# A change to a kernel

A Trainium2 kernel in raw Bass. Each change is traced through the code before it is run; then its result is given, and at the end why.

## The inputs

From the reference program:

~~~python
D_MODEL = 2048
BATCH = 1
SEQ = 256
DEPTH = 1
DEC_BATCH = 8
DEC_SEQ = 1
PAST_LEN = 2048
PAGE_SIZE = 128
HEAD_DIM = 64
ATT_W = D_MODEL // 4
RWKV_W = (3 * D_MODEL) // 8
CONV_W = D_MODEL - ATT_W - RWKV_W
ATT_HEADS = ATT_W // HEAD_DIM
RWKV_HEADS = RWKV_W // HEAD_DIM
W_LORA = 64
A_LORA = 64
G_LORA = 128
RWKV_PROJ = 3 * RWKV_W + W_LORA + A_LORA + G_LORA
MIX_PROJ = 3 * ATT_W + RWKV_PROJ + 3 * CONV_W
D_FF = ((8 * D_MODEL) // 3 + 255) // 256 * 256
CONV_K = 3
DILATION_GROUPS = ((128, 1), (512, 4), (2048, 16))
SWA_BUF = 2048
NORM_EPS = 1e-6
RWKV_GN_EPS = 64e-5
kernel_name = "hybrid_rwkv7_dilated_swa_shortconv_step"
~~~

The reference program's inputs, by name, type and shape:

~~~text
x_prompt: float32 [1, 256, 2048]
x_sample: float32 [8, 1, 2048]
cache_swa_k: float32 [1, 8, 2048, 8, 64]
cache_swa_v: float32 [1, 8, 2048, 8, 64]
state_wkv: float32 [1, 8, 12, 64, 64]
state_shift: float32 [1, 8, 2560]
state_conv: float32 [1, 8, 2, 768]
ffn1_norm: float32 [1, 2048]
ffn1_w_gate: float32 [1, 2048, 5632]
ffn1_w_up: float32 [1, 2048, 5632]
ffn1_w_down: float32 [1, 5632, 2048]
mix_norm: float32 [1, 2048]
w_in: float32 [1, 2048, 6400]
q_norm: float32 [1, 64]
k_norm: float32 [1, 64]
rwkv_mu: float32 [1, 2560]
rwkv_w0: float32 [1, 768]
rwkv_w2: float32 [1, 64, 768]
rwkv_a0: float32 [1, 768]
rwkv_a2: float32 [1, 64, 768]
rwkv_g2: float32 [1, 128, 768]
rwkv_k_k: float32 [1, 768]
rwkv_k_a: float32 [1, 768]
rwkv_r_k: float32 [1, 12, 64]
rwkv_ln_w: float32 [1, 768]
rwkv_ln_b: float32 [1, 768]
conv_w: float32 [1, 3, 768]
conv_b: float32 [1, 768]
w_out: float32 [1, 2048, 2048]
ffn2_norm: float32 [1, 2048]
ffn2_w_gate: float32 [1, 2048, 5632]
ffn2_w_up: float32 [1, 2048, 5632]
ffn2_w_down: float32 [1, 5632, 2048]
~~~

## The kernel

This version passes the check below. Parts that the changes do not touch are left out, as marked.

~~~python
from contextlib import ExitStack
import numpy as np
import concourse.bass as bass
from concourse import mybir
F32 = mybir.dt.float32
F32R = mybir.dt.float32r
BF16 = mybir.dt.bfloat16
U32 = mybir.dt.uint32
ACT = mybir.ActivationFunctionType
ALU = mybir.AluOpType
AX = mybir.AxisListType
P = 128
# ... lines 13 to 17 left out
N = T + NB
KT = D // P
FT = FF // P
MT = MIX // P
CK = 4
CW = 2 * P
RING = 4
RW = 768
RT = RW // P
H = 12
C = 64
# ... lines 29 to 34 left out
GU_PER, DN_PER, IN_PER, OUT_PER = 8, 12, 4, 4
GU1 = 0
DN1 = GU1 + GU_PER * FT // 2
IN = DN1 + DN_PER * KT // 2
OUT_K0 = (0, 12, 4, 8)
OUT = IN + IN_PER * MT // 2
GU2 = OUT + OUT_PER * KT // 2
# ... lines 42 to 44 left out
VA = dict(ffn1=0, mix=16, ffn2=32, mu=48)
# ... lines 46 to 48 left out
def tables():
# ... lines 50 to 63 left out
    for s in (1, 2, 4, 8, 16, 32):
        up = (r // s % 2 == 0) & (c // s == r // s + 1)
        lo = (c // s % 2 == 0) & (r // s == c // s + 1)
        m += [up, lo]
# ... lines 68 to 86 left out
def build(nc, t, o):
    ctx = ExitStack()
    base = 16512
    def at(name, shape, dt, off):
        return nc.alloc_sbuf_tensor_at(name, shape, dt, offset=base + off)
    raw = at("raw", [P, RING, CK, CW], F32, 0)
    wH = at("wH", [P, RING, CK, CW], F32R, 16384)
    wL = at("wL", [P, RING, CK, CW], F32R, 32768)
# ... lines 95 to 123 left out
    mixH = at("mixH", [P, KT, N], F32R, M0)
    mixL = at("mixL", [P, KT, N], F32R, M0 + 16896)
    A0 = M0
    PB = M0 + 40128
    pj = at("pj", [P, MT, N], F32, PB)
# ... lines 129 to 140 left out
    kb = [at("kb0", [P, 3, 512], F32, A0 + 23552),
          at("kb1", [P, 3, 512], F32, PB + 30 * N * 4 - 12288),
          at("kb2", [P, 3, 512], F32, PB + 30 * N * 4 - 6144)]
# ... lines 144 to 162 left out
    G = RT * N * 4
    F0 = PB + 32 * N * 4
    L0 = F0 + G
    aT = at("aT", [P, RT, N], F32, 32768 + G)
    bT = at("bT", [P, RT, N], F32, PB + G)
    ksq = at("ksq", [P, RT, N], F32, PB + G)
    gg = at("gg", [P, RT, N], F32, M0 + 21120)
    bv = at("bv", [P, RT, N], F32, M0 + 33792)
    sw = at("sw", [P, RT, N], F32, L0)
    aa = at("aa", [P, RT, N], F32, L0 + G)
    kk = at("kk", [P, RT, N], F32, L0 + 2 * G)
    lc = at("lc", [P, RT, N], F32, L0 + 3 * G)
    kf = at("kf", [P, RT, N], F32, 0)
    rd = at("rd", [P, RT, N], F32, 16384 - G)
    gr = at("gr", [P, RT, N], F32, 32768)
    lora = at("lora", [P, 2, RW], F32, M0 + 4224)
    dif = at("dif", [P, 2, N], F32, E0 + 6144)
    dif24 = at("dif24", [P, 2, N], F32, E0 + 12544)
    rst = at("rst", [P, T], F32, E0 + 12544)
    hd = at("hd", [P, 22], F32, E0 + 14656)
    hs0 = at("hs0", [H, RW], F32, A0 + 29696)
    hs = at("hs", [H, RW], F32, M0 + 5760)
    hn = at("hn", [H, N], F32, E0 + 13568)
    pvs = at("pvs", [P, 4, NB], F32, E0 + 8256)
    picked = at("picked", [P, 96], F32, E0 + 7712)
    omk = at("omk", [P, RT], F32, K0 + 5248)
    S1 = at("S1", [96, C, C], F32, 16384)
    S2 = at("S2", [96, C, C], F32, 32768)
    sT = at("sT", [96, 3, P], F32, M0 + 4224)
    sv = at("sv", [96, 6, C], F32, PB + 30 * N * 4)
    ycat = at("ycat", [96, 2, C], F32, PB + 30 * N * 4 + 1536)
    cm = at("cm", [P, 16, C], F32, E0 + 8448)
    HB = H * C * 4
    bk = at("bk", [P, RT, 2, 4 * C], F32, L0)
    inner = at("inner", [P, 11 * H, C], F32, L0 + 4 * HB)
    zz = at("zz", [P, 2 * H, C], F32, M0 + 33792)
    early = at("early", [P, 2 * H, C], F32, PB + G)
    last_uv = at("last_uv", [P, H, C], F32, E0 + 4224)
    def inner_slots(*ks):
        return [inner[:, k * H:k * H + H, :] for k in ks]
    Zq = Wq = [zz[:, n * H:n * H + H, :] for n in range(2)]
    FQ_AT, TOKA_AT = (3, 4), (1, 2)
    Aak = Fq = inner_slots(*FQ_AT)
    toka = inner_slots(*TOKA_AT)
    Xq = [m.rearrange("p (i t) c -> p i t c", t=2) for m in inner_slots(7, 8)]
    Aq = inner_slots(0, 6)
    Qq = inner_slots(9, 10)
    UV = [early[:, 0:H, :], early[:, H:2 * H, :]] + inner_slots(5) + [last_uv[:]]
    AR_AT, KB_AT = (7, 0, 3, 4), (8, 10, 6, 9)
    AR, KB = inner_slots(*AR_AT), inner_slots(*KB_AT)
    states = [inner[:, k:k + RT, :] for k in (H, H + RT, 2 * H)] + [ST[:]]
    lr = at("lr", [P, 2, RT, 2 * C], F32, PB)
    LR = [lr[:, 0], lr[:, 1], inner_slots(KB_AT[0])[0].rearrange("p (i w) c -> p i (w c)", w=2)]
# ... lines 216 to 225 stand in the diff
    ps = ctx.enter_context(nc.psum_tensor("ps", [P, 8, 512], F32))
    sems = {}
    def S(name):
        if name not in sems:
            sems[name] = ctx.enter_context(nc.semaphore(name))
        return sems[name]
    q_dram = nc.dram_tensor("q_rows", (4 * NB, P), F32, kind="Internal").ap()
    s_dram = nc.dram_tensor("wkv_rows", (6 * 48, P), F32, kind="Internal").ap()
    block = ctx.enter_context(nc.Block())
    def w_view(name):
        return t[name][0].rearrange("(kt p) f -> p kt f", p=P)
    views = {n: w_view(n) for n in ("ffn1_w_gate", "ffn1_w_up", "ffn1_w_down", "w_in", "w_out",
                                    "ffn2_w_gate", "ffn2_w_up", "ffn2_w_down")}
    def number(first, per, i, k):
        return i * per + (first + k)
    def load(sp, view, k0, nk, pair, first, per, i, k, fresh=False):
        if not fresh:
            sp.wait_ge(S("tail_made"), number(first, per, i, k) - RING + 1)
        sp.dma_start(raw[:, k % RING, 0:nk, :], view[:, k0:k0 + nk, bass.ds(pair * CW, CW)]
                     ).then_inc(S(f"landed{k % RING}"), 16)
    def head(act, nk, first, per, i, k, fresh=False):
        act.wait_ge(S(f"landed{k % RING}"), i * (16 * (per // RING)) + 16 * (first // RING + k // RING + 1))
        if not fresh:
# ... lines 249 to 278 stand in the diff
                                wH[:, k % RING, 0:nk, :].bitcast(F32), ALU.subtract
                                ).then_inc(S("tail_made"), 1)
    def products(pe, vH, vL, k0, nk, bank, start, stop, first, per, i, k):
        pe.wait_ge(S("tail_made"), number(first, per, i, k) + 1)
        for q in range(nk):
            for half in range(2):
                cols = slice(half * P, half * P + P)
                out = ps[:, bank + half, 0:N][:, ::-1]
                high, low = vH[:, k0 + q, :][:, ::-1], vL[:, k0 + q, :][:, ::-1]
                a, b = start and q == 0, stop and q == nk - 1
                nc.tensor.matmul(out, wH[:, k % RING, q, cols], high, start=a, stop=False)
                nc.tensor.matmul(out, wH[:, k % RING, q, cols], low, start=False, stop=False)
                last = nc.tensor.matmul(out, wL[:, k % RING, q, cols], high, start=False, stop=b)
        last.then_inc(S("chunk_used"), 1)
    def two(ap):
        return ap[:].unsqueeze(1).broadcast_to([P, 2, N])
    def early(q):
        return isinstance(q, int) and q < 2
    def squares_and_heads(act, w, q, slot):
        squares(act, w, q, slot)
        x_heads(act, w, q)
    def squares(act, w, q, slot):
        act.wait_ge(S("x_ready"), 8 * w + 1 + q)
        if w or not early(q):
            act.wait_ge(S("squares_added"), 8 * w - 1 + q)
        nc.scalar.activation(sq[:, slot, :, :], xr[:, bass.ds(q * 2, 2), :], ACT.Square
                             ).then_inc(S("squares_made"), 1)
    def x_heads(act, w, q):
        act.wait_ge(S("x_ready"), 8 * w + 1 + q)
        for e in range(2):
            nc.scalar.activation(xH[:, bass.ds(q * 2 + e, 1), :], xr[:, bass.ds(q * 2 + e, 1), :], ACT.Copy,
                                 scale=vcol[:, 0, bass.ds(q * 2 + (16 * w + e), 1)]
                                 ).then_inc(S("x_head"), 1)
    def x_tails(dve, w, q):
        dve.wait_ge(S("x_head"), 16 * w + 2 + q * 2)
        for e in range(2):
            nc.vector.scalar_tensor_tensor(
                xL[:, bass.ds(q * 2 + e, 1), :], xr[:, bass.ds(q * 2 + e, 1), :],
# ... lines 317 to 319 left out
    def x_add(dve, w, q, bank, factor, used):
        dve.wait_ge(S("chunk_used"), used)
# ... lines 322 to 341 left out
    def gate_scale(dve, u, first, p):
        dve.wait_ge(S("chunk_used"), first + 4 + p * GU_PER)
# ... lines 344 to 347 left out
    def hidden(dve, u, first, p):
        dve.wait_ge(S("chunk_used"), first + GU_PER + p * GU_PER)
# ... lines 350 to 353 left out
    def hidden_head(act, u, p):
        act.wait_ge(S("hidden_made"), FT // 2 * u + 1 + p)
        nc.scalar.activation(hH[:, bass.ds(p * 2, 2), :], hf[:], ACT.Copy).then_inc(S("hidden_head"), 1)
# ... lines 357 to 361 left out
    def sp_ffn(sp, u, gu, dn, name):
        def step(i, first=0):
            for k in range(first, GU_PER):
                load(sp, views[name + ("_w_gate" if k < 4 else "_w_up")], CK * (k % 4), CK, i, gu, GU_PER, i, k)
# ... lines 366 to 392 left out
    def sp_in(sp):
        for lo, hi, shift in ((0, 6, 0), (6, 15, 10), (15, 16, 0), (16, 22, -7), (22, 25, -16)):
            with sp.Fori(lo, hi) as i:
                for k in range(4):
                    load(sp, views["w_in"], CK * k, CK, i + shift, IN, IN_PER, i, k)
    def sp_out(sp):
        sp.wait_ge(S("decayed"), 3)
        for k in range(4):
            if k == 2:
                sp.wait_ge(S("transitions_out"), 3)
            load(sp, views["w_out"], OUT_K0[k], CK, 0, OUT, OUT_PER, 0, k)
        with sp.Fori(1, KT // 2) as i:
            for k in range(4):
                load(sp, views["w_out"], OUT_K0[k], CK, i, OUT, OUT_PER, i, k)
    def act_ffn(act, u, gu, dn):
        def gate_up(i, first_pair):
            for k in range(RING if first_pair and u == 0 else 0, 5):
# ... lines 410 to 412 left out
                head(act, CK, gu, GU_PER, i, k)
# ... lines 414 to 417 left out
            for k in range(5, GU_PER):
# ... lines 419 to 421 left out
                head(act, CK, gu, GU_PER, i, k)
# ... lines 423 to 451 left out
    def stage_y(act, q, slot):
# ... lines 453 to 455 left out
        nc.scalar.activation(yst[:, slot, :, :], ps[:, 2 * slot, :].rearrange("p (b c) -> p b c", b=2), ACT.Copy
                             ).then_inc(S("y_staged"), 1)
        nc.scalar.activation(yss[:, slot, :], ps[0:NB, 2 * slot + 1, 0:CW], ACT.Copy).then_inc(S("y_staged"), 1)
    def act_in(act):
        for k in range(4):
            head(act, CK, IN, IN_PER, 0, k)
        squares_and_heads(act, 1, KT // 2 - 1, 1)
        for k in range(4):
            head(act, CK, IN + 4, IN_PER, 0, k)
        norm_root(act, 1)
        for k in range(4):
            head(act, CK, IN + 8, IN_PER, 0, k)
# ... lines 468 to 484 left out
        for i in range(3, MT // 2):
            for k in range(4):
                head(act, CK, IN, IN_PER, i, k)
            for part in beside.get(i, []):
                part()
    def act_out(act):
        def pair(i, jj):
            for k in range(4):
                if isinstance(i, int) and i == 0:
                    act.wait_ge(S("sample_state_out"), 16 * (k + 1))
                head(act, CK, OUT + 4 * jj, 8, i, k)
# ... lines 496 to 500 left out
    def dve_ffn(dve, u, gu, dn):
        def gate_up(i, first_pair):
            for k in range(RING if first_pair and u == 0 else 0, 4):
                tail(dve, CK, gu, GU_PER, i, k)
# ... lines 505 to 508 left out
            tail(dve, CK, gu, GU_PER, i, 4)
# ... lines 510 to 513 left out
            for k in range(5, GU_PER):
                tail(dve, CK, gu, GU_PER, i, k)
# ... lines 516 to 547 left out
    def y_add(dve, q, slot, used):
        dve.wait_ge(S("chunk_used"), used)
# ... lines 550 to 558 left out
    def project(dve, q, bank):
        dve.wait_ge(S("chunk_used"), IN + IN_PER + q * IN_PER)
# ... lines 561 to 563 left out
    def dve_in(dve):
        for k in range(4):
            tail(dve, CK, IN, IN_PER, 0, k)
        x_add(dve, 1, KT // 2 - 1, 6, 0.5, IN)
        x_tails(dve, 1, KT // 2 - 1)
        for k in range(4):
            tail(dve, CK, IN + 4, IN_PER, 0, k)
        norm_reciprocal(dve, 1)
        project(dve, 0, 0)
        for k in range(4):
            tail(dve, CK, IN + 8, IN_PER, 0, k)
# ... lines 575 to 600 left out
        for i in range(3, MT // 2):
            for k in range(4):
                tail(dve, CK, IN, IN_PER, i, k)
# ... lines 604 to 608 left out
    def dve_out(dve):
        def pair(i, jj):
            for k in range(4):
                tail(dve, CK, OUT + 4 * jj, 8, i, k)
            x_add(dve, 2, i * 2 + (jj - 1), 6 - 2 * jj, 1.0, OUT + 4 * jj + i * 8)
# ... lines 614 to 618 left out
    def pe_ffn(pe, u, gu, dn):
        w = 2 * u
        def gate_up(i, first_pair):
            for k in range(GU_PER):
# ... lines 623 to 628 left out
                products(pe, xH, xL, CK * (k % 4), CK, 0 if k < 4 else 2, k % 4 == 0, k % 4 == 3,
# ... lines 630 to 668 left out
    def pe_in(pe):
        for k in range(4):
            pe.wait_ge(S("x_tail"), 16 + 4 * (k + 1))
            products(pe, xH, xL, CK * k, CK, 0, k == 0, k == 3, IN, IN_PER, 0, k)
        norm_sum(pe, 1)
        for k in range(4):
            products(pe, xH, xL, CK * k, CK, 2, k == 0, k == 3, IN + 4, IN_PER, 0, k)
        for k in range(4):
            if k == 0:
                pe.wait_ge(S("projected"), 1)
            products(pe, xH, xL, CK * k, CK, 0, k == 0, k == 3, IN + 8, IN_PER, 0, k)
        beside = {
            6: [lambda: pe_vectors(pe)],
            7: [lambda: pe_head_sums(pe, 0)],
            8: [lambda: pe_head_sums(pe, 1)],
            9: [lambda: pe_token_major(pe)],
            10: [lambda: pe_sample_rows(pe)],
            11: [lambda: pe_scores(pe, 0)],
            12: [lambda: pe_scores(pe, 1)],
            16: [lambda: pe_turn_probs(pe, 0)],
            17: [lambda: pe_turn_probs(pe, 1)],
            18: [lambda: pe_values(pe)],
            19: [lambda: pe_turn_key_scores(pe), lambda: pe_turn_state_rows(pe)],
            21: [lambda: pe_turn_sample_probs(pe)],
            22: [lambda: pe_sample_values(pe, 0)],
            23: [lambda: pe_collect_values(pe, 0), lambda: pe_sample_values(pe, 1), lambda: pe_key_sums(pe),
                 lambda: pe_gate(pe, (0, 1))],
            24: [lambda: pe_gate(pe, (8, 9, 10, 11))],
        }
        for i in range(3, MT // 2):
            pe.wait_ge(S("projected"), i - 1)
            for k in range(4):
                products(pe, xH, xL, CK * k, CK, 2 * (i % 2), k == 0, k == 3, IN, IN_PER, i, k)
                if i == 24 and k < 3:
                    pe_gate(pe, (2 * k + 2, 2 * k + 3))
            for part in beside.get(i, []):
                part()
    def pe_out(pe):
        def pair(i, jj):
            if not (isinstance(i, int) and i == 0):
# ... lines 709 to 717 stand in the diff
                pair(i, jj)
    def pool_squares(pool, w):
        def add(q, slot):
            pool.wait_ge(S("squares_made"), 8 * w + 1 + q)
            pool.wait_ge(S("squares_added"), 8 * w + q)
            nc.gpsimd.tensor_tensor(acc[:], acc[:], sq[:, slot, :, :], ALU.add).then_inc(S("squares_added"), 1)
        pool.wait_ge(S("squares_made"), 8 * w + 1)
        nc.gpsimd.tensor_copy(acc[:], sq[:, 0, :, :]).then_inc(S("squares_added"), 1)
        add(1, 1)
        with pool.Fori(1, 4) as i:
            for jj in range(2):
                add(i * 2 + jj, jj)
    def row_view(name, width=None):
        return t[name][0].rearrange("(r c) -> r c", c=P)
    def act_start(act):
        for name, r, n in (("ffn1_norm", "ffn1", 16), ("mix_norm", "mix", 16), ("ffn2_norm", "ffn2", 16),
                           ("rwkv_mu", "mu", 20)):
            act.dma_start(vrowa[VA[r]:VA[r] + n, :], row_view(name)).then_inc(S("base_in"), 16)
        act.wait_ge(S("constants_set"), 3)
        nc.scalar.activation(sd[:, 0:1], ep, ACT.Square)
        act.wait_ge(S("vectors_a_set"), 1)
        for k in range(RING):
            x_heads(act, 0, 2 * k)
            x_heads(act, 0, 2 * k + 1)
            head(act, CK, GU1, GU_PER, 0, k, fresh=True)
    X_IN = ("x_in", "x_in1", "x_in2", "x_in3")
    def sp_start(sp):
        xp = t["x_prompt"][0].rearrange("(b p) f -> p b f", p=P)
        sp.dma_start(cb[:], t["c_base"]).then_inc(S("base_in"), 16)
        sp.dma_start(xsin[:], t["x_sample"].rearrange("b s f -> (b s) f")).then_inc(S("x_in"), 16)
        for k in range(RING):
            cols = slice(k * CK * P, (k + 1) * CK * P)
            sp.dma_start(xin[:, :, cols], xp[:, :, cols]).then_inc(S(X_IN[k]), 16)
            load(sp, views["ffn1_w_gate"], CK * k, CK, 0, GU1, GU_PER, 0, k, fresh=True)
    def pool_start(pool):
        nc.gpsimd.memset(ones[:], 1.0).then_inc(S("constants_set"), 1)
        nc.gpsimd.memset(ep, EPS).then_inc(S("constants_set"), 1)
# ... lines 755 to 792 left out
    def dve_start(dve):
# ... lines 794 to 802 left out
        for k in range(RING):
# ... lines 804 to 809 left out
            tail(dve, CK, GU1, GU_PER, 0, k)
# ... lines 811 to 850 left out
    def act_split_conv(act):
        act.wait_ge(S("conv_made"), 1)
        nc.scalar.activation(mixH[:, 10:16, :], pu, ACT.Copy).then_inc(S("conv_head"), 1)
    def act_shift(act):
        act.wait_ge(S("shift_turned"), 1)
        nc.scalar.activation(zoT[:], ps[0:60, 4, 0:P], ACT.Copy).then_inc(S("state_rows"), 1)
        nc.scalar.activation(so[0:120, 0, :], ps[0:120, 4, P:T], ACT.Copy).then_inc(S("state_rows"), 1)
        nc.scalar.activation(so[0:60, 1, :], ps[0:60, 4, T:384], ACT.Copy).then_inc(S("state_rows"), 1)
# ... lines 859 to 900 left out
    def mix(dve, q, d, cols):
        v, j, s = nc.vector, 2 * column_pair(q) - 12, seat(q)
        for i in range(2):
            v.scalar_tensor_tensor(pj[:, s + i, cols], d[:, i, cols], mu(j + i), pj[:, s + i, cols], ALU.mult, ALU.add
                                   ).then_inc(S("mixed"), 1)
    def dve_token_shift(dve, steps):
        v = nc.vector
        for q in steps:
# ... lines 909 to 920 left out
            mix(dve, q, dif, slice(0, N))
    def dve_last_samples(dve):
# ... lines 923 to 929 left out
        mix(dve, q, dif, slice(T, N))
    def dve_last_tokens(dve):
# ... lines 932 to 940 left out
        mix(dve, q, dif24, slice(0, T))
    def dve_split_conv(dve):
# ... lines 943 to 945 left out
        v.tensor_tensor(mixL[:, 10:16, :], pu, mixH[:, 10:16, :].bitcast(F32), ALU.subtract
# ... lines 947 to 972 left out
    def pe_scores(pe, g):
        if g == 0:
            pe.wait_ge(S("sample_rows"), 1)
        for h in range(4 * g, 4 * g + 4):
            f = slice(h % 2 * C, h % 2 * C + C)
# ... lines 978 to 991 left out
    def pe_values(pe):
        pe.wait_ge(S("probs_v"), 4)
        pe.wait_ge(S("probs_a"), 4)
        for h in range(8):
            out = ps[h % 2 * C:h % 2 * C + C, 4 + h // 2, 0:T]
            d = slice(h * C, h * C + C)
# ... lines 998 to 1021 left out
    def pe_sample_values(pe, n):
# ... lines 1023 to 1027 left out
        for g in range(3):
            for b in TRIPLES[n]:
                rows = slice(b % 3 * 32, b % 3 * 32 + 32)
# ... lines 1031 to 1040 left out
    def act_sample_values(act, n):
# ... lines 1042 to 1046 left out
        nc.scalar.activation(vm[0:32 * k, n % 2, :], ps[0:32 * k, 4, :], ACT.Copy).then_inc(S("values_out"), 1)
# ... lines 1048 to 1054 left out
    def act_kv(act):
        act.wait_ge(S("kv_turned"), 1)
        nc.scalar.activation(kv[:], ps[:, 4:8, :], ACT.Copy).then_inc(S("kv_rows"), 1)
    def act_exp(act, b):
        if b == 0:
            act.wait_ge(S("score_max"), 1)
        cols = slice(P, 384) if b else slice(0, P)
        for h in range(8):
            nc.scalar.activation(sc[:, h, cols], sc[:, h, cols], ACT.Exp, bias=am[:, 16 + b * 8 + h:17 + b * 8 + h],
                                 scale=0.125).then_inc(S("exp_made"), 1)
    def act_probs(act, g):
        for h in (4 * g + 1, 4 * g + 3):
            act.wait_ge(S("probs_turned"), h + 1)
            nc.scalar.activation(sc[:, h, :], ps[:, 4 + h % 4, 0:384], ACT.Copy).then_inc(S("probs_a"), 1)
    def act_attended(act):
        act.wait_ge(S("attended"), 1)
        nc.scalar.activation(pq[:, :, 0:T], ps[:, 4:8, 0:T], ACT.Copy).then_inc(S("attend_out"), 1)
# ... lines 1072 to 1093 left out
    def act_keep_picked(act):
        act.wait_ge(S("values_collected"), 3)
        act.wait_ge(S("mixed"), 20)
        nc.scalar.activation(picked[:, 0:32], ps[:, 5, 0:32], ACT.Copy).then_inc(S("values_out"), 1)
        nc.scalar.activation(picked[:, 32:96], ps[:, 5, 64:128], ACT.Copy).then_inc(S("values_out"), 1)
    def act_split_attention(act):
        nc.scalar.activation(mixH[:, 0:4, 0:T], pq[:, :, 0:T], ACT.Copy).then_inc(S("attention_head"), 1)
    def act_split_samples(act):
        act.wait_ge(S("sample_out"), 2)
        nc.scalar.activation(mixH[:, 0:4, T:N], osm[:, 32:64].rearrange("p (b j) -> p j b", b=NB), ACT.Copy
# ... lines 1104 to 1138 left out
    def dve_probs(dve, b):
        v = nc.vector
        w = T if b else P
        cols = slice(P, 384) if b else slice(0, P)
        dve.wait_ge(S("exp_made"), 8 * b + 8)
        mult = catt[:, 384:768][:, cols].unsqueeze(1).broadcast_to([P, 8, w])
        link(v.tensor_tensor(sc[:, :, cols], sc[:, :, cols], mult, ALU.mult), dve)
        link(v.tensor_reduce(am[:, 32 + 8 * b:40 + 8 * b], sc[:, :, cols], AX.X, ALU.add), dve)
        link(v.reciprocal(am[:, 48 + 8 * b:56 + 8 * b], am[:, 32 + 8 * b:40 + 8 * b]), dve)
        v.tensor_tensor(sc[:, :, cols], sc[:, :, cols], spread(am[:, 48 + 8 * b:56 + 8 * b], w), ALU.mult
# ... lines 1149 to 1187 left out
    def dve_sample_out(dve):
# ... lines 1189 to 1193 left out
        for a in range(2):
            f = slice(a * C, a * C + C)
            v.tensor_tensor(oo[f, :], picked[f, 32:96].rearrange("p (m a) -> p m a", a=2)[:, :, a], osf[f, :], ALU.add
                            ).then_inc(S("sample_out"), 1)
    def dve_split_attention(dve):
        dve.wait_ge(S("gains_spread"), 1)
        dve.wait_ge(S("attention_head"), 1)
        nc.vector.tensor_tensor(mixL[:, 0:4, 0:T], pq[:, :, 0:T], mixH[:, 0:4, 0:T].bitcast(F32), ALU.subtract
                                ).then_inc(S("attention_split"), 1)
    def dve_split_samples(dve):
        dve.wait_ge(S("attention_head"), 2)
        dve.wait_ge(S("sample_out"), 2)
        nc.vector.tensor_tensor(mixL[:, 0:4, T:N], osm[:, 32:64].rearrange("p (b j) -> p j b", b=NB),
                                mixH[:, 0:4, T:N].bitcast(F32), ALU.subtract).then_inc(S("attention_split"), 1)
    def pool_attention(pool):
# ... lines 1209 to 1264 left out
        pool.wait_ge(S("chunk_used"), OUT)
# ... lines 1266 to 1270 left out
    def pool_rwkv(pool):
# ... lines 1272 to 1281 left out
        pool.wait_ge(S("grams_made"), 6)
# ... lines 1283 to 1308 left out
        for k in range(4):
            rows = slice(k * 16, k * 16 + 16)
# ... lines 1311 to 1318 left out
            if k:
                pool.wait_ge(S("sample_state_out"), 16 * k)
            pool.dma_start(o[9][0].rearrange("b h v k -> (b h) v k")[:, rows, :], S1[:, rows, :]
                           ).then_inc(S("sample_state_out"), 16)
        pool.wait_ge(S("sample_state_out"), 64)
        pool.wait_ge(S("final_state"), 1)
        for a in range(2):
            pool.dma_start(o[4][0, 0].rearrange("(j a) v k -> a v j k", a=2)[a], wkT[:, :, a * C:a * C + C]
# ... lines 1327 to 1338 left out
    def pe_gate(pe, ms):
        for m in ms:
# ... lines 1341 to 1353 left out
            cols = slice(j * P, j * P + P)
            if m < 12:
                a, b = lora[HALF[m % 2], 0, cols], pj[HALF[m % 2], 30, :]
            else:
                a, b = lora[:, 1, cols], pj[:, 31, :]
# ... lines 1359 to 1392 left out
    def turn_tokens(pe, src, half, first):
        for j in range(RT):
            last = nc.tensor.transpose(ps[:, first + j // 3, j % 3 * P:j % 3 * P + P],
                                       src[:, j, half * P:half * P + P], ident)
# ... lines 1397 to 1409 left out
    def act_gate(act, ms):
        for m in ms:
# ... lines 1412 to 1420 left out
            else:
                ins = nc.scalar.activation(gg[:, j, :], src, ACT.Copy)
            ins.then_inc(S("gates_out"), 1)
    def act_gates(act):
# ... lines 1425 to 1441 left out
        ex(sT[:].rearrange("p q c -> p (q c)"), ps[0:96, 5, 0:384], ACT.Copy).then_inc(S("vectors_staged"), 1)
# ... lines 1443 to 1447 left out
        def stage(n):
            act.wait_ge(S("tokens_turned"), n + 1)
            first = (6, 4)[n]
            for cp in range(2):
                ex(UV[2 * n + cp][HALF[cp]].rearrange("p (b h) c -> p b (h c)", b=2),
                   ps[HALF[cp], first:first + 2, 0:384], ACT.Copy).then_inc(S("tokens_staged"), 1)
        def readers(n):
            act.wait_ge(S("tokens_turned"), n + 3)
            ex(toka[n].rearrange("p (b h) c -> p b (h c)", b=2), ps[:, 2 * n:2 * n + 2, 0:384], ACT.Copy
# ... lines 1457 to 1467 left out
    def identity(m):
        nc.scalar.activation(m[:], cm[:, 0, :].unsqueeze(1).broadcast_to([P, H, C]), ACT.Copy
# ... lines 1470 to 1534 left out
    def dve_bonus(dve):
# ... lines 1536 to 1538 left out
        ins.then_inc(S("bonus_made"), 1)
    SU, IU, SL = 1, 2, 3
    LEVELS = 5
    HALF = (slice(0, C), slice(C, P))
# ... lines 1543 to 1558 left out
    def threes(m, rows=slice(0, P)):
# ... lines 1560 to 1562 left out
    def chunk(n):
        return slice(n * C, n * C + C)
# ... lines 1565 to 1576 left out
    def pe_gram(pe, left, right, n, first):
# ... lines 1578 to 1580 left out
        last.then_inc(S("grams_made"), 1)
    def pe_inverse(pe):
# ... lines 1583 to 1594 left out
        with pe.Fori(0, LEVELS) as lv:
            for n in range(2):
                pe.wait_ge(S("grams_out"), n + 3)
                pe.wait_ge(S("z_level"), lv * 2 + (n + 1))
                for i in range(RT):
                    pair = Zq[n][:, 2 * i:2 * i + 2, :].rearrange("p b c -> p (b c)")
                    last = nc.tensor.transpose(wide(slice(0, P), 4 + 2 * n, i), pair, ident)
# ... lines 1602 to 1614 left out
    def pe_own_values(pe, m, first):
# ... lines 1616 to 1618 left out
        last.then_inc(S("grams_made"), 1)
# ... lines 1620 to 1626 left out
    def pe_turn_keys(pe, n, first):
        for i in range(RT):
            k = n % 2 * 2 * C
            last = nc.tensor.transpose(wide(slice(0, P), first, i), bk[:, i, n // 2, k:k + 2 * C], ident)
        last.then_inc(S("tokens_turned"), 1)
    def pe_reads(pe, n, first):
# ... lines 1633 to 1637 left out
        last.then_inc(S("grams_made"), 1)
# ... lines 1639 to 1661 left out
    def pe_carried(pe, n):
        for i, b in both():
            last = nc.tensor.matmul(place(HALF[b], n, i), LR[n - 1][HALF[b], i, C:2 * C], states[n - 1][HALF[b], i, :],
                                    start=False, stop=i == 5)
        last.then_inc(S("states_made"), 1)
# ... lines 1667 to 1674 left out
    def pe_carried_outputs(pe, n, first):
        for i, b in both():
            last = nc.tensor.matmul(read_at(n, b, i, first), states[n - 1][HALF[b], i, :],
                                    LR[n - 1][HALF[b], i, 0:C], start=False, stop=n % 2 == 1 and i % 3 == 2)
        if n % 2:
            last.then_inc(S("outputs"), 1)
    def pe_chunks(pe):
        pe_inverse(pe)
        pe_own_values(pe, 0, 4)
        pe_own_values(pe, 1, 6)
        pe.wait_ge(S("z_level"), 11)
        pe_reads(pe, 0, 0)
        pe.wait_ge(S("z_level"), 12)
        pe_reads(pe, 1, 2)
        pe.wait_ge(S("tokens_staged"), 8)
        pe_solved(pe, 0, 4)
        pe.wait_ge(S("grams_out"), 5)
        pe_turn_keys(pe, 0, 0)
        pe.wait_ge(S("grams_out"), 6)
        pe_turn_keys(pe, 1, 2)
        pe.wait_ge(S("solved_v"), 3)
        pe.wait_ge(S("solved_a"), 3)
        pe_solved(pe, 1, 4)
        pe.wait_ge(S("tokens_staged"), 9)
        pe_turn_keys(pe, 2, 0)
        pe.wait_ge(S("tokens_staged"), 10)
        pe_turn_keys(pe, 3, 2)
        pe.wait_ge(S("solved_v"), 6)
        pe.wait_ge(S("solved_a"), 6)
        pe_reads(pe, 2, 4)
        pe_reads(pe, 3, 6)
        pe.wait_ge(S("tokens_staged"), 12)
        pe_clear(0, 4)
        for n in range(4):
            pe_written(pe, n)
        pe.wait_ge(S("grams_out"), 8)
        pe_first_transitions(pe)
        pe.wait_ge(S("transitions_out"), 1)
        pe.wait_ge(S("states_out"), 1)
# ... lines 1714 to 1729 stand in the diff
        pe.wait_ge(S("sample_y"), 2)
        nc.tensor.matmul(ps[:, 7, 408:456], ycat[:].rearrange("p a e -> p (a e)"), cgat[:, 0:48],
                         start=True, stop=True).then_inc(S("sample_turned"), 1)
        pe_bonus(pe, 0)
        pe_group_sums(pe, 1)
        pe_group_squares(pe, 0)
# ... lines 1736 to 1744 stand in the diff
            last = nc.tensor.transpose(pf[0:C, 1024 + j * P:1024 + j * P + P], ST[:, j, :], ident)
        last.then_inc(S("state_turned"), 1)
        pe_ahead(pe, 1)
    GROUP = ((slice(0, P), 0, 2), (slice(P, N), 6, 3))
    def group_bank(part):
        cols, b, _ = GROUP[part]
        w = cols.stop - cols.start
        return ps[:, b:b + 2, 0:3 * w].rearrange("p b (j c) -> p b j c", c=w)
    def tiles(m, part):
        return m[:, :, GROUP[part][0]].rearrange("p (b j) c -> p b j c", j=3)
    def pe_group_sums(pe, part):
        pe.wait_ge(S("outputs_out"), part + 1)
        if part:
            pe.wait_ge(S("sample_y_placed"), 1)
        for j in range(RT):
            last = nc.tensor.matmul(group_bank(part)[:, j // 3, j % 3, :], blk, yo[:, j, GROUP[part][0]],
                                    start=True, stop=True)
        last.then_inc(S("group_sums"), 1)
    def pe_group_squares(pe, part):
        cols, _, b = GROUP[part]
        pe.wait_ge(S("group_squares"), part + 1)
        if part:
            pe.wait_ge(S("states_out"), 4)
        for j in range(RT):
            last = nc.tensor.matmul(ps[0:H, b, 0:cols.stop - cols.start], hd[:, 10 - 2 * j:22 - 2 * j], pr[:, j, cols],
                                    start=j == 0, stop=j == RT - 1)
        last.then_inc(S("group_squared"), 1)
    def pe_group_spread(pe, part):
        pe.wait_ge(S("gains_spread"), 1)
        pe.wait_ge(S("head_scale"), part + 2)
        for j in range(RT):
            last = nc.tensor.matmul(group_bank(part)[:, j // 3, j % 3, :], hs[:, j * P:j * P + P],
                                    hn[:, GROUP[part][0]], start=True, stop=True)
        last.then_inc(S("head_spread"), 1)
    def dve_group_centre(dve, part):
        dve.wait_ge(S("group_sums"), 2 * part + 1)
        nc.vector.scalar_tensor_tensor(tiles(yo, part), group_bank(part), -1.0 / C, tiles(yo, part),
                                       ALU.mult, ALU.add).then_inc(S("group_centred"), 1)
    def act_group_squares(act, part):
        cols = GROUP[part][0]
        act.wait_ge(S("group_centred"), part + 1)
        nc.scalar.activation(pr[:, :, cols], yo[:, :, cols], ACT.Square).then_inc(S("group_squares"), 1)
    def act_group_root(act, part):
        cols, _, b = GROUP[part]
        act.wait_ge(S("group_squared"), part + 1)
        nc.scalar.activation(hn[:, cols], ps[0:H, b, 0:cols.stop - cols.start], ACT.Sqrt, bias=eps[0:H, 1:2],
                             scale=1.0 / C).then_inc(S("head_root"), 1)
    def dve_group_scale(dve, part):
        cols = GROUP[part][0]
        dve.wait_ge(S("head_root"), part + 2)
        nc.vector.reciprocal(hn[:, cols], hn[:, cols]).then_inc(S("head_scale"), 1)
    def dve_group_gate(dve, part):
        v, out = nc.vector, group_bank(part)
        dve.wait_ge(S("head_spread"), part + 2)
        link(v.tensor_tensor(out, out, tiles(yo, part), ALU.mult), dve)
# ... lines 1800 to 1802 left out
    def bonus_bank(part):
        cols = GROUP[part][0]
        w = cols.stop - cols.start
        return ps[:, 4:6, 0:3 * w].rearrange("p b (j c) -> p b j c", c=w)
    def pe_bonus(pe, part):
        pe.wait_ge(S("bonus_made"), part + 1)
# ... lines 1809 to 1814 left out
    def dve_bonus_values(dve, part):
        dve.wait_ge(S("group_sums"), 2 * part + 2)
        nc.vector.tensor_tensor(tiles(bv, part), bonus_bank(part), tiles(pvr, part), ALU.mult
                                ).then_inc(S("bonus_made"), 1)
    def act_bonus_shift(act, part):
        cols = GROUP[part][0]
        act.wait_ge(S("bonus_made"), part + 2)
        for j in range(RT):
            nc.scalar.activation(bv[:, j, cols], bv[:, j, cols], ACT.Identity, bias=vec("lnb", j)
                                 ).then_inc(S("bonus_out"), 1)
    def act_rwkv_head(act, part):
        act.wait_ge(S("rwkv_made"), part + 1)
        act.wait_ge(S("head_spread"), 3)
        nc.scalar.activation(tiles(mixH[:, 4:10, :], part), group_bank(part), ACT.Copy).then_inc(S("rwkv_head"), 1)
    def dve_rwkv_tail(dve, part):
        dve.wait_ge(S("rwkv_head"), part + 1)
        nc.vector.tensor_tensor(tiles(mixL[:, 4:10, :], part), group_bank(part),
                                tiles(mixH[:, 4:10, :], part).bitcast(F32), ALU.subtract).then_inc(S("rwkv_split"), 1)
    def act_chunks(act):
        cp = nc.scalar.activation
        for lv in range(LEVELS):
            for n in range(2):
                act.wait_ge(S("level_x"), 2 * lv + n + 1)
                cp(Xq[n].rearrange("p (g i) t c -> p g (i t c)", g=2), ps[:, 4 + 2 * n:6 + 2 * n, 0:384], ACT.Copy
                   ).then_inc(S("level_x_out"), 1)
                act.wait_ge(S("level_q"), 2 * lv + n + 1)
                cp(split(Qq[n]), region(2 * n), ACT.Copy).then_inc(S("level_q_out"), 1)
        for m in range(2):
            act.wait_ge(S("grams_made"), 7 + m)
            cp(split(Fq[m]), region(4 + 2 * m), ACT.Copy).then_inc(S("tokens_staged"), 1)
        def keys(n):
            act.wait_ge(S("tokens_turned"), n + 5)
            first = n % 2 * 2
            cp(KB[n][:].rearrange("p (g q) c -> p g (q c)", g=2), ps[:, first:first + 2, 0:384], ACT.Copy
               ).then_inc(S("tokens_staged"), 1)
        def solved(m):
            act.wait_ge(S("solved"), m + 1)
            cp(threes(Wq[m][:, RT:H]), wide_half(slice(0, P), 6, 2, 0), ACT.Copy).then_inc(S("solved_a"), 1)
            for q in range(2):
                R = HALF[1 - q]
                cp(threes(UV[2 * m + q][:, RT:H], R), wide_half(R, 6, 2, 1), ACT.Copy).then_inc(S("solved_a"), 1)
        for m in range(2):
# ... lines 1857 to 1870 stand in the diff
        act_bonus_shift(act, 0)
        act_group_root(act, 1)
        act_bonus_shift(act, 1)
        act_rwkv_head(act, 0)
        act_rwkv_head(act, 1)
        act.wait_ge(S("state_turned"), 1)
        cp(wkT[:].rearrange("p j c -> p (j c)"), pf[0:C, 1024:1024 + RW], ACT.Copy
           ).then_inc(S("final_state"), 1)
    def dve_level(dve, k):
        n = k % 2
        nc.vector.copy_predicated(Zq[n][:].rearrange("p (h b) c -> p b h c", b=2), mask(4 + k // 2 * 2, True), region(2 * n)).then_inc(S("z_level"), 1)
    def dve_gram(dve, k, out, m, first):
        dve.wait_ge(S("grams_made"), k)
        nc.vector.tensor_tensor(split(out), region(first), mask(m), ALU.mult).then_inc(S("grams_out"), 1)
    def dve_inverse(dve):
        v = nc.vector
        dve.wait_ge(S("tables_in"), 32)
        dve.wait_ge(S("identities"), 2)
        dve.wait_ge(S("decayed"), 2)
        dve.wait_ge(S("grams_made"), 1)
        dve_level(dve, 0)
        dve.wait_ge(S("grams_made"), 2)
        dve_gram(dve, 2, Aq[0], SL, 4)
        dve.wait_ge(S("grams_made"), 3)
        dve_level(dve, 1)
        dve_gram(dve, 4, Aq[1], SL, 6)
        dve.wait_ge(S("decays"), 3)
        dve_gram(dve, 5, Aak[0], SU, 4)
        dve_gram(dve, 6, Aak[1], SU, 6)
        dve_split_attention(dve)
        dve_split_samples(dve)
        dve_split_conv(dve)
        for lv in range(LEVELS):
            for n in range(2):
                dve.wait_ge(S("level_z"), 2 * lv + n + 1)
                dve_level(dve, 2 * (lv + 1) + n)
            if lv == 3:
                dve.wait_ge(S("sample_parts"), 1)
                v.tensor_reduce(smal[:, 0:C], S2[:, :, 0:C // 2], AX.X, ALU.add).then_inc(S("sample_sums"), 1)
                dve.wait_ge(S("sample_parts"), 2)
                v.tensor_reduce(smal[:, C:C + 2], ycat[:], AX.X, ALU.add).then_inc(S("sample_sums"), 1)
    def dve_chunks(dve):
        v = nc.vector
        dve_inverse(dve)
        def reads(n):
            first = (0, 2, 4, 6)[n]
            dve.wait_ge(S("grams_made"), n + 9)
            v.tensor_tensor(split(AR[n]), region(first), mask(IU), ALU.mult).then_inc(S("grams_out"), 1)
        def solved(m):
            dve.wait_ge(S("solved"), m + 1)
            v.tensor_copy(threes(Wq[m][:, 0:RT]), wide_half(slice(0, P), 4, 2, 0)).then_inc(S("solved_v"), 1)
            for q in range(2):
                R = HALF[1 - q]
                v.tensor_copy(threes(UV[2 * m + q][:, 0:RT], R), wide_half(R, 4, 2, 1)).then_inc(S("solved_v"), 1)
        def transition(n):
            first = (4, 6, 4)[n - 1]
            if n == 1:
                dve.wait_ge(S("attention_split"), 2)
            out = LR[n - 1].rearrange("p (g i) (w c) -> p g i w c", g=2, w=2)
            dve.wait_ge(S("transitions"), n)
            eye = cm[:, 0:1, :].unsqueeze(1).broadcast_to([P, 2, 3, C])
            linked([v.tensor_tensor(out[:, :, :, 1, :], wide_half(slice(0, P), first, 2, 1), eye, ALU.add)], dve)
            v.tensor_tensor(out[:, :, :, 0, :], wide_half(slice(0, P), first, 2, 0),
                            rd[:, :, chunk(n)].rearrange("p (g i) c -> p g i c", g=2), ALU.add
                            ).then_inc(S("transitions_out"), 1)
        def state(n):
            dve.wait_ge(S("states_made"), n)
            v.tensor_tensor(states[n - 1][:], ps[:, n - 1, 0:384].rearrange("p (j c) -> p j c", c=C),
                            spread(wc[:, :, n - 1], C), ALU.mult).then_inc(S("states_out"), 1)
        reads(0)
        reads(1)
        solved(0)
        solved(1)
        dve.wait_ge(S("sample_parts"), 3)
        v.tensor_reduce(smy[:], S2[:, :, 0:C // 2], AX.X, ALU.add).then_inc(S("sample_sums"), 1)
# ... lines 1946 to 1963 stand in the diff
        dve_bonus_values(dve, 1)
# ... lines 1965 to 1973 stand in the diff
        act_chunks(act)
    def dve_rwkv(dve):
        dve_gates(dve)
        dve_chunks(dve)
    def pe_rwkv(pe):
        pe_gates(pe)
        pe_chunks(pe)
    @block.sync
    def _(sp):
        sp_start(sp)
        sp_ffn(sp, *FFN[0])
        sp_in(sp)
        sp_out(sp)
        sp_ffn(sp, *FFN[1])
    @block.scalar
    def _(act):
        act_start(act)
        act_ffn(act, *FFN[0][:3])
        act_in(act)
        act_rwkv(act)
        act_out(act)
        act_ffn(act, *FFN[1][:3])
    @block.vector
    def _(dve):
        dve_start(dve)
        dve_ffn(dve, *FFN[0][:3])
        dve_in(dve)
        project(dve, MT // 2 - 1, 0)
        dve_rwkv(dve)
        dve_out(dve)
        dve_ffn(dve, *FFN[1][:3])
    @block.tensor
    def _(pe):
        pe_start(pe)
        pe_ffn(pe, *FFN[0][:3])
        pe_in(pe)
        pe_rwkv(pe)
# ... lines 2011 to 2051 left out
~~~

## The check

Each version is built for the chip and then run in the instruction-level simulator with its race detector on. The run must end, and the outputs must be finite and agree with the reference within bounds. A version can fail by a data race, a semaphore race, a deadlock, NaN or inf, wrong values, a read of memory that it has not written, or a refusal by the build. The simulator fills memory that was never written with NaN and refuses most reads of bytes that still belong to an earlier tile. The race detector takes semaphore waits and drains, with what follows from them, as order. Queue order serves between TensorE's matmuls and transposes, except in the row-tile case below; on another engine it does not order a compute instruction's write after an earlier compute instruction's read, whatever the distance. It also counts as data races, when nothing orders them, two engines on one PSUM bank and 32-partition quadrant, reads included; two matmuls from different row tiles of one tiling mode into one bank and quadrant; and two Pool instructions in which different Q7 cores both read or both write the same 16 partitions, the cores being counted from each operand's start partition. A wait on an engine's compute instruction covers its earlier compute instructions. Most reads of SBUF or PSUM bytes last written under another tensor's name are refused, padding included.

## Change 1, to the kernel above

~~~diff
--- before.py
+++ after.py
@@ -216,10 +216,10 @@
     assert L0 + 15 * HB <= E0 and E0 + 4224 + HB <= E0 + 8448
     zero = at("zero", [P, C], F32, E0 + 7456)
     ahead = {k: (at(f"wH{k}", [P, CK, CW], F32R, hi), at(f"wL{k}", [P, CK, CW], F32R, lo))
-             for k, hi, lo in ((1, F0, PB + G), (2, L0 + 4 * HB, L0 + 4 * HB + 4096),
+             for k, hi, lo in ((0, F0, F0 + 8192), (1, F0 + 4096, PB + G), (2, L0 + 4 * HB, L0 + 4 * HB + 4096),
                                (3, L0 + 4 * HB + 8192, L0 + 4 * HB + 12288))}
-    wkT = at("wkT", [C, RT, P], F32, L0)
-    yo = at("yo", [P, RT, N], F32, L0 + HB)
+    wkT = at("wkT", [C, RT, P], F32, PB)
+    yo = at("yo", [P, RT, N], F32, L0 + 4 * HB - G)
     lnwr = at("lnwr", [H, RW], F32, M0 + 16896)
     smy = at("smy", [96, C], F32, E0 + 2272)
     assert base + K0 + 5280 <= 229344
@@ -249,30 +249,45 @@
             act.wait_ge(S("chunk_used"), number(first, per, i, k) - RING + 1)
         nc.scalar.activation(wH[:, k % RING, 0:nk, :], raw[:, k % RING, 0:nk, :], ACT.Copy
                              ).then_inc(S("head_made"), 1)
-    def ahead_of(k):
-        return ahead[k] if k else (wH[:, 0], wL[:, 0])
     def head_ahead(act, k):
         act.wait_ge(S(f"landed{k}"), 16 * (OUT // RING + 1))
         act.wait_ge(S("chunk_used"), OUT + k - RING + 1)
-        if k == 0:
-            act.wait_ge(S("sample_state_out"), 16)
-        nc.scalar.activation(ahead_of(k)[0][:], raw[:, k], ACT.Copy).then_inc(S("head_made"), 1)
+        nc.scalar.activation(ahead[k][0][:], raw[:, k], ACT.Copy).then_inc(S("head_made"), 1)
     def tail_ahead(dve, k):
         dve.wait_ge(S("head_made"), OUT + k + 1)
-        high, low = ahead_of(k)
+        high, low = ahead[k]
         nc.vector.tensor_tensor(low[:], raw[:, k], high[:].bitcast(F32), ALU.subtract).then_inc(S("tail_made"), 1)
-    def pe_ahead(pe, k):
+    def pe_ahead(pe, k, qs=range(CK)):
         pe.wait_ge(S("tail_made"), OUT + k + 1)
-        high, low = ahead_of(k)
-        for q in range(CK):
+        for q in qs:
             for half in range(2):
-                cols = slice(half * P, half * P + P)
-                acc_to = ps[:, 4 + half, 0:N][:, ::-1]
-                mH, mL = mixH[:, OUT_K0[k] + q, :][:, ::-1], mixL[:, OUT_K0[k] + q, :][:, ::-1]
-                nc.tensor.matmul(acc_to, high[:, q, cols], mH, start=k == 0 and q == 0, stop=False)
-                nc.tensor.matmul(acc_to, high[:, q, cols], mL, start=False, stop=False)
-                last = nc.tensor.matmul(acc_to, low[:, q, cols], mH, start=False, stop=k == 3 and q == CK - 1)
-        last.then_inc(S("chunk_used"), 1)
+                ahead_product(k, q, half, 0, mixH, k == 0 and q == 0)
+                ahead_product(k, q, half, 0, mixL)
+                last = ahead_product(k, q, half, 1, mixH)
+        if CK - 1 in qs:
+            last.then_inc(S("chunk_used"), 1)
+    def ahead_product(k, q, half, part, mix, start=False, stop=False):
+        cols = slice(half * P, half * P + P)
+        return nc.tensor.matmul(ps[:, 4 + half, 0:N][:, ::-1], ahead[k][part][:, q, cols],
+                                mix[:, OUT_K0[k] + q, :][:, ::-1], start=start, stop=stop)
+    def pe_ahead_rwkv(pe):
+        pe.wait_ge(S("head_made"), OUT + 4)
+        pe.wait_ge(S("rwkv_head"), 2)
+        for k in (2, 3):
+            for q in range(CK):
+                for half in range(2):
+                    ahead_product(k, q, half, 0, mixH)
+        pe.wait_ge(S("rwkv_split"), 2)
+        for k in (2, 3):
+            for q in range(CK):
+                for half in range(2):
+                    ahead_product(k, q, half, 0, mixL)
+        for k in (2, 3):
+            pe.wait_ge(S("tail_made"), OUT + k + 1)
+            for q in range(CK):
+                for half in range(2):
+                    last = ahead_product(k, q, half, 1, mixH, stop=k == 3 and q == CK - 1)
+            last.then_inc(S("chunk_used"), 1)
     def tail(dve, nk, first, per, i, k):
         dve.wait_ge(S("head_made"), number(first, per, i, k) + 1)
         nc.vector.tensor_tensor(wL[:, k % RING, 0:nk, :], raw[:, k % RING, 0:nk, :],
@@ -709,9 +724,7 @@
                 pe.wait_ge(S("x_ready"), 15 + jj + i * 2)
             for k in range(4):
                 products(pe, mixH, mixL, OUT_K0[k], CK, 4 + 2 * jj, k == 0, k == 3, OUT + 4 * jj, 8, i, k)
-        pe.wait_ge(S("rwkv_split"), 2)
-        pe_ahead(pe, 2)
-        pe_ahead(pe, 3)
+        pe_ahead_rwkv(pe)
         pair(0, 1)
         with pe.Fori(1, KT // 4) as i:
             for jj in range(2):
@@ -1714,16 +1727,16 @@
         pe_carried(pe, 1)
         pe_transition(pe, 3, 4)
         pe.wait_ge(S("transitions_out"), 2)
+        pe.wait_ge(S("states_out"), 2)
+        pe_carried(pe, 2)
         pe_clear(6, 2)
         pe_fresh_outputs(pe, 0, 6)
-        pe.wait_ge(S("states_out"), 2)
-        pe_carried(pe, 2)
         pe_carried_outputs(pe, 1, 6)
         pe.wait_ge(S("transitions_out"), 3)
+        pe.wait_ge(S("states_out"), 3)
+        pe_carried(pe, 3)
         pe_clear(4, 2)
         pe_fresh_outputs(pe, 1, 4)
-        pe.wait_ge(S("states_out"), 3)
-        pe_carried(pe, 3)
         pe_carried_outputs(pe, 2, 4)
         pe_carried_outputs(pe, 3, 4)
         pe_group_sums(pe, 0)
@@ -1736,9 +1749,10 @@
         pe_bonus(pe, 1)
         pe_group_squares(pe, 1)
         pe_group_spread(pe, 0)
+        pe.wait_ge(S("bonus_made"), 3)
+        pe_ahead(pe, 0, (0, 1))
         pe_group_spread(pe, 1)
-        pe.wait_ge(S("bonus_made"), 3)
-        pe_ahead(pe, 0)
+        pe_ahead(pe, 0, (2, 3))
         pe.wait_ge(S("states_out"), 4)
         pe.wait_ge(S("head_root"), 3)
         for j in range(RT):
@@ -1857,14 +1871,17 @@
             solved(m)
             keys(2 * m)
             keys(2 * m + 1)
+        head_ahead(act, 0)
+        act.wait_ge(S("grams_made"), 12)
+        head_ahead(act, 1)
         for m in range(2):
             first = (6, 4)[m]
             act.wait_ge(S("outputs"), m + 1)
             cp(yo[:, :, m * P:m * P + P].rearrange("p (g i) c -> p g i c", g=2),
                ps[:, first:first + 2, 0:384].rearrange("p g (i c) -> p g i c", i=3), ACT.Copy
                ).then_inc(S("outputs_out"), 1)
-            head_ahead(act, 2 * m)
-            head_ahead(act, 2 * m + 1)
+        head_ahead(act, 2)
+        head_ahead(act, 3)
         act_group_squares(act, 0)
         act_group_root(act, 0)
         act_group_squares(act, 1)
@@ -1946,18 +1963,19 @@
         reads(2)
         reads(3)
         state(1)
+        tail_ahead(dve, 0)
         transition(1)
+        transition(2)
         state(2)
-        transition(2)
+        transition(3)
         state(3)
-        transition(3)
-        tail_ahead(dve, 0)
+        dve.wait_ge(S("outputs"), 1)
         tail_ahead(dve, 1)
+        state(4)
         dve.wait_ge(S("sample_turned"), 2)
         v.tensor_copy(yo[:, :, T:N].rearrange("p j b -> p b j"),
                       ps[:, 7, 408:456].rearrange("p (b j) -> p b j", b=NB)).then_inc(S("sample_y_placed"), 1)
         dve_group_centre(dve, 0)
-        state(4)
         dve_bonus_values(dve, 0)
         dve_group_centre(dve, 1)
         dve_group_scale(dve, 0)
@@ -1965,9 +1983,9 @@
         dve_group_scale(dve, 1)
         dve_group_gate(dve, 0)
         dve_group_gate(dve, 1)
-        tail_ahead(dve, 2)
         dve_rwkv_tail(dve, 0)
         dve_rwkv_tail(dve, 1)
+        tail_ahead(dve, 2)
         tail_ahead(dve, 3)
     def act_rwkv(act):
         act_gates(act)
~~~

### Trace

1. The diff, hunk by hunk.
- Layout: `ahead` gains k=0 (high at F0, low at F0+8192). k=1's high moves to F0+4096, `wkT` from L0 to PB, `yo` from L0+HB to L0+4*HB-G.
- Helpers: `ahead_of` goes, as does the `sample_state_out` wait for k=0. `pe_ahead` takes `qs`. `ahead_product` and `pe_ahead_rwkv` are new, on banks 4 and 5.
- `pe_out`: calls `pe_ahead_rwkv`.
- PE chunks: `pe_carried(2)` and `(3)` move ahead of the clears and fresh outputs.
- PE tail: `pe_ahead(0)` is split around `pe_group_spread(1)`.
- ACT: heads 0 and 1 come before the output copies, with a `grams_made` 12 wait between them. Heads 2 and 3 come after both copies.
- DVE: `tail_ahead(0)` follows `state(1)`, the transitions run one step earlier, `outputs` 1 is awaited before `tail_ahead(1)`, and `state(4)` moves up. The rwkv tails come before `tail_ahead(2)`.

2. Bytes. N=264, G=6*264*4=6336, HB=3072, L0=F0+6336. One ahead piece is 4*256*4=4096.
- wH0: F0..F0+4096. wH1: F0+4096..F0+8192, that is up to L0+1856.
- wL0: L0+1856..L0+5952.
- yo: L0+12288-6336=L0+5952..L0+12288. wH2 starts at L0+12288.
The pieces abut without overlap. wL1 at PB+6336..PB+10432 is unchanged. `wkT` takes PB..PB+3072, inside `lr`.

3. Does ACT write wH1 over `bk` bytes still being read? `bk` is L0..L0+12288. `pe_turn_keys` reads it, and `pe_reads` perhaps (its body is left out). The grams count is 1-6, then 7 and 8 for own values, then 9, 10, 11, 12 for reads 0 to 3, in line with `grams_made, n + 9`. `act.wait_ge(S("grams_made"), 12)` therefore follows reads(3), and with it all the key turns earlier on the TensorE queue. The wait closes it.

4. wH0 is written without that wait. It ends at F0+4096, below `bk`. ACT has passed `keys(3)`, whose `tokens_turned` 8 follows the inverse, so any DVE work in `dve_inverse` (`dve_split_conv` among it) is finished. Part of what lies at F0 is in left-out lines. Only a reader such as `pe_reads(2)` or `(3)` with an operand at F0 would be exposed, and the printed lines show none.

5. wL0 is written by DVE in `tail_ahead(0)`, after `reads(3)` waited for `grams_made` 12 on the same queue. That is a semaphore order against the PE readers of `bk`. The wait `head_made` OUT+1 covers wH0 before it is read. Raw slot 0 landed after `decayed` 3, as `sp_out` shows.

6. wL1 covers UV[0] and part of UV[1]. Their last readers should be `pe_written` and `pe_fresh_outputs(0, 6)`, since banks 6 and 7 serve chunks 0 and 1. `pe_carried_outputs(1, 6)` increments `outputs` after both, and DVE waits `outputs` 1 explicitly. This replaces the order formerly given through ACT, so the early head 1 does not loosen it.

7. PE and DVE by hand.
- PE waits transitions_out 1 and states_out 1, then runs carried(1), giving states_made 2, and transition 3 into banks 4 and 5.
- DVE: state(1), tail 0, T1, T2 (banks 6 and 7, transitions 2), state(2), T3 (transitions 3), state(3).
- PE waits transitions_out 2 and states_out 2; both come without needing carried(2). Then carried(2), giving states_made 3, clear of banks 6 and 7 after T2's read, fresh 0, carried outputs 1, giving outputs 1.
- PE waits transitions_out 3 and states_out 3. State(3) needs only states_made 3. Then carried(3), giving states_made 4, and clear of banks 4 and 5 after T3's read.
- DVE waits outputs 1, already reached, then tail 1, then state(4) on states_made 4.
No cycle. ACT's head 1 precedes its `outputs` waits, so tail 1 does not hang on it.

8. T3 writes LR[2], which is KB[0] in slot 8, earlier than before. It waits `transitions` 3, whose increment follows `pe_written` and all transitions in TensorE order. Fresh outputs use AR (slots 7, 0, 3, 4) by the names; their body is left out. State(3) fills slot 2's first half, toka[1], after carried(2), so after the transitions. State(2) fills slot 1's second half after carried(1). No printed reader is hit.

9. `transitions_out` 3 releases raw slots 2 and 3 over `rd` (10048..16384) sooner. T3's second instruction is the last printed reader of `rd` and carries the increment. Heads 2 and 3 need those loads and nothing before T3 needs them, so no deadlock.

10. PSUM. State(4) reads bank 3. `pe_group_squares(1)` on bank 3 waits states_out 4, and the part-0 squares use bank 2, whose reader state(3) was awaited. Group sums 0 use banks 0 and 1, read by states 1 and 2, awaited earlier. `pe_ahead(0,(0,1))` starts banks 4 and 5 after `bonus_made` 3. DVE reaches `bonus_values(1)` after `scale(0)`, needing head_root 2, which ACT raises after PE's group_squared 1, and group_sums 4; PE issues group_squared 1 and group_sums 4 before that wait. `pe_group_spread(1)` then uses banks 6 and 7, so the open group in 4 and 5 keeps its bits. The transposes use banks 2 and 3.

11. Does the split count `chunk_used` right? `(0, 1)` skips the increment and `(2, 3)` gives it once; k=1 uses the full range; `pe_ahead_rwkv` gives one each for k=2 and 3. The total is OUT+4, which `x_add` for pair (0,0) expects. Start is set only at k=0, q=0, once for each half's bank. Every k, q, half gets high*H, high*L and low*H, so the sum is complete.

12. `pe_ahead_rwkv` operands. Rows 4..11 of mixH: 4..9 come from `rwkv_head` 2, 10 and 11 from the conv split long before. `head_made` OUT+4 covers wH2 and wH3. The mixL products wait `rwkv_split` 2 and the low products their `tail_made`. DVE's tails read banks 0, 1, 6, 7 while PE writes 4 and 5: no collision. `hs` lies over mixH rows 5..8, and the rwkv head waits head_spread 3, after the last spread.

13. wH2 to wL3 cover inner slots 0..5, with AR, states and UV[2]. Heads 2 and 3 now follow ACT's `outputs` 2 wait, set after carried outputs 3. Closed.

14. `wkT` over `lr`: ACT writes it after `state_turned`, behind every carried output. Its store was already ahead of FFN reuse somewhere; which semaphore frees PB afterwards is left out.

15. The removed wait `sample_state_out` 16 guarded wH[:, 0] against S1. wH slot 0 is now first written in `pair(0,1)`, where `act.wait_ge(S("sample_state_out"), 16 * (k + 1))` stands. The first wL write follows `head_made` OUT+5, and through it `chunk_used` OUT+1. PE reaches that only after DVE's later increments, so the S2 reduction is covered.

16. Weighing. No fault is established. The riskiest new access is ACT's write of wH1 over `bk`, closed by the `grams_made` 12 wait. What remains is hidden tenants of F0 before reads 2 and 3, and the release of PB after the `wkT` store; either would show as a data race. The forecast is that the version passes.

Verdict before the run: it passes the check (chance of passing: 80 in 100).

### Result

The version passed the check.

## Why change 1 passed

A near version failed with a data race:

~~~text
RaceCondition: Single-core race (core 0)
WRITE(wH1_151) without proper synchronization with prior op READ(bk_142) which is PE instruction #9869, but this WRITE is only synchronized with PE instructions through #9868.
Prior Instruction I-9150 :  PE Matmult wait:S[solved_a]>=6 out=[dt.float32@ps_set+2048:[[4096, 64], [1, 64]]] in=[dt.float32@rd_123_set+128:[[1584, 64], [1, 64]], dt.float32@bk_142_set+256:[[3072, 64], [1, 64]]] start_tensor_calc=True stop_tensor_calc=True tile_size=(64, 64) tile_position=(0, 0) 
[cut]
~~~

From that version to this one:

~~~diff
--- before.py
+++ after.py
@@ -219,5 +219,5 @@
              for k, hi, lo in ((0, F0, F0 + 8192), (1, F0 + 4096, PB + G), (2, L0 + 4 * HB, L0 + 4 * HB + 4096),
                                (3, L0 + 4 * HB + 8192, L0 + 4 * HB + 12288))}
-    wkT = at("wkT", [C, RT, P], F32, L0 + 10 * HB)
+    wkT = at("wkT", [C, RT, P], F32, PB)
     yo = at("yo", [P, RT, N], F32, L0 + 4 * HB - G)
     lnwr = at("lnwr", [H, RW], F32, M0 + 16896)
@@ -1873,4 +1873,5 @@
             keys(2 * m + 1)
         head_ahead(act, 0)
+        act.wait_ge(S("grams_made"), 12)
         head_ahead(act, 1)
         for m in range(2):
~~~

The tightest spot is ACT's early write of wH1, now at `F0 + 4096` and ending at L0+1856, inside `bk`, which starts at L0. The rule is the check's: a write needs a semaphore wait behind an earlier read on another engine.

`act.wait_ge(S("grams_made"), 12)` supplies it. `reads(n)` waits `n + 9`, so 12 means `pe_reads(3, 6)` is done, and `pe_reads(2, 4)` and all key turns precede it on the TensorE queue.

The near version lacks this wait. Its message names `WRITE(wH1_151)` against `READ(bk_142)`, a matmul that waits `solved_a` 6 and writes ps element 2048, bank 4, which fits `pe_reads(2, 4)`. It reads bk from element 256, byte 1024, within the 1856 shared bytes. The latest TensorE point that ACT had waited for before the write was likely `tokens_turned` 8 in `keys(3)`, met by the key turns just before those reads (the `chunk_used` waits in `head_ahead` come later in ACT's queue but ask only for OUT-3 and OUT-2, which TensorE passed long before); this fits "only synchronized with PE instructions through #9868".

In the kernel before the change `head_ahead(act, 1)` followed the first `outputs` wait, and wH1 lay at F0, ending below L0. The near version also put `wkT` at `L0 + 10 * HB`; its message does not concern that, and wkT at that place is otherwise untested here.

On a chip. No chip run of this version is shown, and a pass in the simulator leaves that open.

The trace in hindsight. The forecast was right. Step 3 decided it: wH1 over `bk`, closed by the wait for 12, exactly the line the near version lacked.

One slip, step 7: "DVE waits outputs 1, already reached". `state(3)` shows only states_made 3, which comes before fresh 0 and carried outputs 1, so the wait may really block. It cannot deadlock, since outputs 1 needs only transitions_out 2 and states_out 2.

Steps 4, 6, 8 and 14 leaned on left-out lines: tenants of F0, the bodies of fresh outputs and written, and the release of PB. The pass settles the doubts over F0 and PB for the simulator only.

To carry over. When a buffer is moved over another engine's operand and its write is also issued earlier, find the last reader and check that the writer waits, directly or through another engine, on a semaphore raised by that read or by a later compute instruction or drain of its engine, not on one raised just before it.
